# A change to a kernel

A Trainium2 kernel in Tile for eight cores. Each change is traced through the code before it is run; then its result is given, and at the end why.

## The inputs

From the reference program:

~~~python
D_MODEL = 1024
BATCH = 1
SEQ = 512
DEPTH = 1
CHUNK = 64
ROPE_THETA = 10000.0
RMS_EPS = 1e-6
NEG_INF = -1e30
A_HEADS = 8
A_HEAD_DIM = 64
A_WIDTH = A_HEADS * A_HEAD_DIM
IDX_HEADS = 8
IDX_DIM = 64
IDX_ROPE_DIM = 32
TOPK_MAX = 256
SPARSE_Q_BLOCK = 32
B_HEADS = 8
B_NOPE_DIM = 64
B_ROPE_DIM = 32
B_QK_DIM = B_NOPE_DIM + B_ROPE_DIM
B_V_DIM = 64
B_WIDTH = B_HEADS * B_V_DIM
Q_LORA = 384
KV_LORA = 256
DENSE_Q_BLOCK = 128
D_MIX = A_WIDTH + B_WIDTH
IN_SPLITS = (A_WIDTH, A_WIDTH, A_WIDTH, A_WIDTH, IDX_HEADS * IDX_DIM, IDX_DIM, IDX_HEADS,
             Q_LORA, KV_LORA, B_ROPE_DIM, B_WIDTH)
D_IN = 4 * A_WIDTH + IDX_HEADS * IDX_DIM + IDX_DIM + IDX_HEADS + Q_LORA + KV_LORA + B_ROPE_DIM + B_WIDTH
kernel_name = "hybrid_dsa_mla_parallel_heads"
_drawn_inputs = setup_float32
def setup_float32(seed: int = 0) -> dict:
    key = jax.random.key(0)
    ks = jax.random.split(key, 12)
    f32 = jnp.float32
    def gain(k, n):
        return 1.0 + 0.02 * jax.random.normal(k, (DEPTH, n), f32)
    x = jax.random.normal(ks[0], (BATCH, SEQ, D_MODEL), f32)
    norm_gain = gain(ks[1], D_MODEL)
    w_in = jax.random.normal(ks[2], (DEPTH, D_MODEL, D_IN), f32) * D_MODEL ** -0.5
    a_q_norm = gain(ks[3], A_HEAD_DIM)
    a_k_norm = gain(ks[4], A_HEAD_DIM)
    b_q_latent_norm = gain(ks[5], Q_LORA)
    b_kv_latent_norm = gain(ks[6], KV_LORA)
    w_uq = jax.random.normal(ks[7], (DEPTH, Q_LORA, B_HEADS * B_QK_DIM), f32) * Q_LORA ** -0.5
    w_ukv = jax.random.normal(ks[8], (DEPTH, KV_LORA, B_HEADS * (B_NOPE_DIM + B_V_DIM)), f32) * KV_LORA ** -0.5
    b_q_norm = gain(ks[9], B_QK_DIM)
    b_k_norm = gain(ks[10], B_QK_DIM)
    w_out = jax.random.normal(ks[11], (DEPTH, D_MIX, D_MODEL), f32) * D_MIX ** -0.5
    return {"x": x, "norm_gain": norm_gain, "w_in": w_in, "a_q_norm": a_q_norm,
            "a_k_norm": a_k_norm, "b_q_latent_norm": b_q_latent_norm,
            "b_kv_latent_norm": b_kv_latent_norm, "w_uq": w_uq, "w_ukv": w_ukv,
            "b_q_norm": b_q_norm, "b_k_norm": b_k_norm, "w_out": w_out}
def setup_float32(seed=0):
    import zlib
    import numpy as np
    out = dict(_drawn_inputs(seed))
    spreads = {}
    factors = {'norm_gain': 6.317,
     'a_q_norm': 8.0,
     'a_k_norm': 8.0,
     'b_q_latent_norm': 8.0,
     'b_kv_latent_norm': 8.0,
     'b_q_norm': 8.0,
     'b_k_norm': 8.0}
    for name, (base, spread) in spreads.items():
        noise = np.random.default_rng([zlib.crc32(name.encode()), seed]).standard_normal(out[name].shape)
        drawn = base * np.exp(spread * noise) if base else spread * noise
        out[name] = __import__('jax').numpy.asarray(drawn.astype(out[name].dtype))
    for name, factor in factors.items():
        out[name] = (out[name] * factor).astype(out[name].dtype)
    return out
def setup_inputs():
    return {k: jnp.asarray(v).astype(jnp.bfloat16) for k, v in setup_float32(0).items()}
~~~

## The kernel

This version passes the check below. Parts that the changes do not touch are left out, as marked.

~~~python
import numpy as np
from concourse import mybir
import concourse.bass as bass
BF = mybir.dt.bfloat16
F16 = mybir.dt.float16
F32 = mybir.dt.float32
ACT = mybir.ActivationFunctionType
ALU = mybir.AluOpType
AX = mybir.AxisListType
NEG = -1e30
ITERS = 3
def input_shard_spec():
    a = ("core_a", "core_b", "hbm")
    return {"w_uq": (None, None, a), "w_ukv": (None, None, a),
            "b_q_latent_norm": (None, a), "b_kv_latent_norm": (None, a)}
def _rope_tables():
    pos = np.arange(512, dtype=np.float32)
    def cs(d):
        h = d // 2
        fr = np.power(np.float32(10000.0), -np.arange(h, dtype=np.float32) * 2.0 / d).astype(np.float32)
        ang = (pos[:, None] * fr[None, :]).astype(np.float32)
        return np.cos(ang), np.sin(ang)
    def lay(a):
        return a.reshape(4, 128, -1).transpose(1, 0, 2).reshape(128, -1)
    ca, sa = cs(64)
    cb, sb = cs(32)
    return lay(np.concatenate([ca, -sa, sa], 1)), lay(np.concatenate([cb, -sb, sb], 1))
def _tables():
# ... lines 29 to 44 left out
    NT = 4 + 4 * ITERS + 4 * (ITERS - 1) + 1 + 4 + 8
# ... lines 46 to 49 left out
    sg = np.array([1, 1, -1, -1.0])
# ... lines 51 to 77 left out
def kernel(tc, ins, outs):
# ... lines 79 to 84 left out
    def const(name, arr, dt=F32):
        npdt = {F32: np.float32, BF: ml_dtypes.bfloat16, F16: np.float16}[dt]
        return nc.inline_tensor(np.ascontiguousarray(arr.astype(npdt)), name=name)
# ... lines 88 to 92 left out
    sp, ac, dve, pe, pl = nc.sync, nc.scalar, nc.vector, nc.tensor, nc.gpsimd
    ac.preload_act_table_set("natural_log_exp_and_others")
    pid = sp.partition_id()
    pidp = pl.partition_id()
    wv = w_in.rearrange("(p k) c -> p k c", k=8)
    with (
        tc.sbuf_pool(name="sb", bufs=1) as sb,
        tc.tile_pool(name="pst", bufs=2, space=bass.MemoryType.PSUM) as pst,
        tc.tile_pool(name="psm", bufs=2, space=bass.MemoryType.PSUM) as psm,
        tc.tile_pool(name="psx", bufs=1, space=bass.MemoryType.PSUM) as psx,
        tc.tile_pool(name="pss", bufs=3, space=bass.MemoryType.PSUM) as pss,
        tc.sbuf_pool(name="wk", bufs=2) as wk,
        tc.sbuf_pool(name="wk4", bufs=4) as wk4,
    ):
        T = lambda name, shape, dt=F32: sb.tile(shape, dt, name=name)
        ev_q = [T(f"ev_q{j}", [128, 8, 16], F16) for j in range(3)]
        ev_c = T("ev_c", [100, 8, 512], F16)
        ev_s = T("ev_s", [16, 512], BF)
        ev_m = [T(f"ev_m{t}", [128, 128 * (t + 1)], BF) for t in range(1, 4)]
        ev_a = T("ev_a", [128, 4, 64], F16)
        ev_b = T("ev_b", [128, 4, 64], F16)
        ev_o = T("ev_o", [128, 8, 512], BF)
        pkt = T("pkt", [128, 780], BF)
        g8 = T("g8", [128, 8], BF)
        wi = T("wi", [128, 8, 136], BF)
        xs = T("xs", [128, 4, 1024], BF)
        pft = T("pft", [128, pf.shape[1]])
        sp.dma_start(out=pkt[:], in_=d_pk[:, :])
        ac.dma_start(out=wi[:, :, 64:136], in_=wv[:, :, 2560:2632])
        sp.dma_start(out=wi[:, :, 0:64], in_=wv[:, :, bass.ds(pid * 64 + 2048, 64)])
        ac.dma_start(out=g8[:], in_=ins["norm_gain"][0].rearrange("(p k) -> p k", k=8))
        for t in range(4):
            (ac if t < 2 else sp).dma_start(out=xs[:, t, :], in_=x[128 * t:128 * (t + 1), :])
        sp.dma_start(out=pft[:], in_=d_pf[:, :])
        wl = T("wl", [128, 8, 100], BF)
        pl.memset(wl[:, :, 48:64], 0.0)
        sp.dma_start(out=wl[:, :, 0:48], in_=wv[:, :, bass.ds(pid * 48 + 2632, 48)])
        sp.dma_start(out=wl[:, :, 64:96], in_=wv[:, :, bass.ds(pid * 32 + 3016, 32)])
        sp.dma_start(out=wl[:, :, 96:100], in_=wv[:, :, bass.ds(pid * 4 + 3272, 4)])
        gl = T("gl", [100, 1], BF)
        pl.memset(gl[:], 1.0)
        sp.dma_start(out=gl[0:48], in_=ins["b_q_latent_norm"][0].rearrange("(p o) -> p o", o=1))
        sp.dma_start(out=gl[64:96], in_=ins["b_kv_latent_norm"][0].rearrange("(p o) -> p o", o=1))
        wa = T("wa", [128, 8, 320], BF)
# ... lines 137 to 139 left out
        sp.dma_start(out=gA[:, 0:64], in_=ins["a_q_norm"][0:1, :].to_broadcast([128, 64]))
        sp.dma_start(out=gA[:, 64:128], in_=ins["a_k_norm"][0:1, :].to_broadcast([128, 64]))
        gB = T("gB", [128, 192], BF)
        sp.dma_start(out=gB[:, 0:96], in_=ins["b_q_norm"][0:1, :].to_broadcast([128, 96]))
        sp.dma_start(out=gB[:, 96:192], in_=ins["b_k_norm"][0:1, :].to_broadcast([128, 96]))
        tA = T("tA", [128, 4, 96])
        sp.dma_start(out=tA[:], in_=d_tabA.rearrange("p (t c) -> p t c", t=4))
        wc = T("wc", [48, 8, 96], BF)
        sp.dma_start(out=wc[:], in_=ins["w_uq"][0].rearrange("(r p) c -> p r c", r=8))
# ... lines 149 to 151 left out
        sp.dma_start(out=wkv[64:96, :, 0:64], in_=wuv[:, :, 0:64])
        sp.dma_start(out=wkv[64:96, :, 96:160], in_=wuv[:, :, 64:128])
        sp.dma_start(out=wkv[96:100, :, 64:96], in_=d_rid[:, :, :])
        cnt_ = T("cnt_", [96, 2, 512], BF)
        sp.dma_start(out=cnt_[:], in_=d_cn[:, :, :])
# ... lines 157 to 159 left out
        for hf in range(2):
# ... lines 161 to 163 left out
        pw = psx.tile([128, 512], F32, name="i")
# ... lines 165 to 179 left out
        tDf = pft[0:96, o:o + 1]
        tgt = pft[0:96, o + 1:o + 5]
        iot = pft[0:96, o + 5:o + 13]
        E = mybir.EngineType
        with tc.collective(
            replica_groups=[list(range(8))],
            shared_outs=[*[e[:] for e in ev_q], ev_c[:], ev_s[:], *[e[:] for e in ev_m], ev_a[:], ev_b[:], ev_o[:]],
            sems=7,
        ) as cc, tc.manual_schedule(engines={E.PE, E.Activation, E.DVE, E.Pool}):
            idf = T("idf", [128, 128], F16)
            wih = T("wih", [128, 8, 136], F16)
            wil = T("wil", [128, 8, 136], F16)
            wif = T("wif", [128, 2, 136])
            g32 = T("g32", [128, 8])
            xT = T("xT", [128, 8, 512], BF)
            ssx = T("ssx", [128, 4])
            r = T("r", [128, 4])
            qk = T("qk_i", [128, 4, 2, 64])
            hl = T("hl", [128, 4, 5, 64], F16)
            m1 = T("m1", [128, 4, 2, 32])
# ... lines 200 to 203 left out
            def warm(n, w=512):
                for _ in range(n):
                    pe.matmul(pw[:, 0:w], dum[:, 0:128], dum[:, 0:w], start=True, stop=True)
            def lnexp(dst, src, scale, eps=1e-6):
                shp = list(src.shape)
                v = wk.tile(shp, F32, name="rs_" + "x".join(map(str, shp)))
                dve.tensor_scalar(out=v[:], in0=src, scalar1=scale, scalar2=eps, op0=ALU.mult, op1=ALU.add)
                ac.activation(v[:], v[:], ACT.Ln)
                ac.activation(dst, v[:], ACT.Exp, scale=-0.5)
            def xtr(t):
                xk = xs[:, t, :].rearrange("p (q k) -> p k q", k=8)
                for half in range(2):
                    ps = pst.tile([128, 4, 128], BF, name="tr")
                    for k in range(4):
                        pe.transpose(ps[:, k, :], xk[:, 4 * half + k, :], idb)
                    dst = xT[:, 4 * half:4 * half + 4, 128 * t:128 * t + 128]
                    if half and t:
                        ac.copy(dst, ps[:])
                    else:
                        dve.tensor_copy(dst, ps[:])
            def sqx(t):
                junk = wk.tile([128, 1024], BF, name="junk")
                if t < 3:
                    ac.activation(junk[:], xs[:, t, :], ACT.Square, accum_out=ssx[:, t:t + 1])
                else:
                    dve.scalar_tensor_tensor(out=junk[:], in0=xs[:, t, :], scalar=1.0, in1=xs[:, t, :],
                                             op0=ALU.mult, op1=ALU.mult, accum_out=ssx[:, t:t + 1])
            psi_box = []
            def psi_mm(t):
                if not psi_box:
                    psi_box.append(psx.tile([128, 4, 128], F32, name="i"))
                psi = psi_box[0]
                for k in range(8):
                    for n, w in enumerate((wih, wil)):
                        pe.matmul(psi[:, t, :], xT[:, k, 128 * t:128 * t + 128], w[:, k, 0:128],
                                  start=(k == 0 and n == 0), stop=(k == 7 and n == 1))
            def half_r(t):
                lnexp(r[:, t - 1:t + 1], ssx[:, t - 1:t + 1], 1.0 / 1024)
            def half_rope(t, fill=(), mid=()):
                psi = psi_box[0]
                s2 = slice(t - 1, t + 1)
                for u in (t - 1, t):
                    ac.mul(qk[:, u].rearrange("p q d -> p (q d)"), psi[:, u, :], r[:, u:u + 1])
                qv = qk[:, s2, :, 0:32].rearrange("p t q (h d) -> p t q h d", h=2)
                m1v = m1[:, s2].rearrange("p t q (h d) -> p t q h d", h=2)
                cb = tB[:, s2, 0:16].unsqueeze(2).to_broadcast([128, 2, 2, 16])
                nsb = tB[:, s2, 16:32].unsqueeze(2).to_broadcast([128, 2, 2, 16])
                psb = tB[:, s2, 32:48].unsqueeze(2).to_broadcast([128, 2, 2, 16])
                for q in range(2):
                    dve.tensor_tensor(out=m1v[:, :, q], in0=qv[:, :, q], in1=cb, op=ALU.mult)
                dve.tensor_tensor(out=m2[:, s2, :, 0:16], in0=qk[:, s2, :, 16:32], in1=nsb, op=ALU.mult)
                dve.tensor_tensor(out=m2[:, s2, :, 16:32], in0=qk[:, s2, :, 0:16], in1=psb, op=ALU.mult)
                dve.tensor_tensor(out=qk[:, s2, :, 0:32], in0=m1[:, s2], in1=m2[:, s2], op=ALU.add)
                for f in fill:
                    f()
                ac.copy(hl[:, s2, 0, :], qk[:, s2, 0, :])
                ac.copy(hl[:, s2, 2:4, :], qk[:, s2, 1:2, :].to_broadcast([128, 2, 2, 64]))
                dve.tensor_tensor(out=hl[:, s2, 1:5:3, :], in0=qk[:, s2], in1=hl[:, s2, 0:4:3, :], op=ALU.subtract)
            def half_tr(t):
                psq = pst.tile([128, 2, 128], F16, name="tr")
                us = [u for u in (t - 1, t) if u > 0]
                for u in us:
                    pe.transpose(psq[:, u % 2, :], hl[:, u, 0:2, :].rearrange("p a b -> p (a b)"), idf[:])
                for u in us:
                    dve.tensor_copy(qs[:, u - 1].rearrange("p r (c i) -> p r c i", i=8),
                                    psq[:, u % 2, :].rearrange("p (c r i) -> p r c i", r=8, i=8))
                psk = pst.tile([128, 2, 2, 128], F16, name="tr")
                for u in (t - 1, t):
                    pe.transpose(psk[:, 0, u % 2, :], hl[:, u, 2:4, :].rearrange("p a b -> p (a b)"), idf[:])
                    pe.transpose(psk[0:64, 1, u % 2, :], hl[:, u, 4, :], idf[:])
                cs2 = slice(128 * (t - 1), 128 * (t + 1))
                dve.tensor_copy(kk[:, cs2], psk[:, 0].rearrange("p a b -> p (a b)"))
                dve.tensor_copy(klo[:, cs2], psk[0:64, 1].rearrange("p a b -> p (a b)"))
            wah = T("wah", [128, 8, 320], F16)
            wlh = T("wlh", [128, 8, 100], F16)
            gl32 = T("gl32", [100, 1])
            def wah_k(k, e):
                def f():
                    if e is dve:
                        dve.tensor_scalar(out=wah[:, k, :], in0=wa[:, k, :], scalar1=g32[:, k:k + 1], scalar2=None,
                                          op0=ALU.mult)
                    else:
                        ac.mul(wah[:, k, :], wa[:, k, :], g32[:, k:k + 1])
                return f
            pl.tensor_copy(idf[:], idb)
# ... lines 289 to 292 left out
            for k in range(8):
                if k < 3:
                    dve.tensor_scalar(out=wih[:, k, :], in0=wi[:, k, :], scalar1=g32[:, k:k + 1], scalar2=None, op0=ALU.mult)
                else:
                    ac.mul(wih[:, k, :], wi[:, k, :], g32[:, k:k + 1])
            pl.tensor_tensor(out=wif[:], in0=wi[:, 6:8], in1=g8[:, 6:8].unsqueeze(2).to_broadcast([128, 2, 136]), op=ALU.mult)
            pl.tensor_tensor(out=wil[:, 6:8], in0=wif[:], in1=wih[:, 6:8], op=ALU.subtract)
            for k in range(6):
                dve.scalar_tensor_tensor(out=wil[:, k, :], in0=wi[:, k, :], scalar=g32[:, k:k + 1],
                                         in1=wih[:, k, :], op0=ALU.mult, op1=ALU.subtract)
            pl.tensor_tensor(out=wlh[:], in0=wl[:], in1=g8[:].unsqueeze(2).to_broadcast([128, 8, 100]), op=ALU.mult)
            pl.tensor_copy(gl32[:], gl[:])
            xtr(1)
# ... lines 306 to 309 left out
            xtr(3)
            psi_mm(2)
            sqx(2)
            sqx(3)
            half_r(1)
            half_r(3)
            half_rope(1)
            psc = psm.tile([100, 512], F32, name="mm")
            def psc_mm(t):
                for k in range(8):
                    pe.matmul(psc[:, 128 * t:128 * t + 128], wlh[:, k, :], xT[:, k, 128 * t:128 * t + 128],
                              start=(k == 0), stop=(k == 7))
            psc_mm(0)
# ... lines 323 to 327 left out
            pl.tensor_copy(xo[:].rearrange("p k (c i) -> p k c i", i=8),
                           xT[:].rearrange("p k (c f) -> p k c f", f=64)[:, :, 2:8, bass.ds(pidp * 8, 8)])
            for k in range(4):
                pl.tensor_tensor(out=wah[:, k, :], in0=wa[:, k, :], in1=g8[:, k:k + 1].to_broadcast([128, 320]), op=ALU.mult)
            cs_ = T("cs", [100, 512], F16)
            csq = T("csq", [100, 512], BF)
            sqs = T("sqs", [2, 512], BF)
            half_rope(3, [lambda: ac.mul(cs_[:], psc[:], gl32[:]), lambda: half_tr(1)])
            ac.activation(csq[:], psc[:], ACT.Square)
            psw = psx.tile([8, 48], F32, name="i")
            for k in range(8):
                for n, w in enumerate((wih, wil)):
                    pe.matmul(psw[:], w[:, k, 128:136], xo[:, k, :], start=(k == 0 and n == 0), stop=(k == 7 and n == 1))
            pssq = psm.tile([2, 512], F32, name="mm")
            half_tr(3)
            pe.matmul(pssq[:], ind, csq[:], start=True, stop=True)
            wT = T("wT", [8, 48])
            ac.copy(wT[:], psw[:])
            ac.copy(sqs[:], pssq[:])
            for k in (4, 5):
                wah_k(k, ac)()
            for k in (6, 7):
                wah_k(k, dve)()
            ic = cc.remote_dma_broadcast_einops(ev_c[:], cs_[:], remote_sem=cc.sems[1], repeat="R p f -> S p R f")
            iq = 0
            for j in range(3):
                iq += cc.remote_dma_broadcast_einops(ev_q[j][:], qs[:, j], remote_sem=cc.sems[0],
                                                     rearrange="R p S f -> S p R f")
            isq = cc.remote_dma_broadcast_einops(ev_s[:], sqs[:], remote_sem=cc.sems[2], repeat="R p f -> S (R p) f")
            cc.wait_inc(cc.sems[0], iq, acquire=[e[:] for e in ev_q])
            cc.wait_inc(cc.sems[1], ic, acquire=[ev_c[:]])
            cc.wait_inc(cc.sems[2], isq, acquire=[ev_s[:]])
            pl.memset(wo[0:1, :, :, 0:1], 0.0)
            for b in (0, 1):
                for q in range(4):
                    sp.dma_start(out=wo[:, b, q, :], in_=wov[b, :, q, :, :])
            gA32 = T("gA32", [128, 2, 64])
            pl.tensor_scalar_mul(gA32[:, 0], gA[:, 0:64], 0.125)
            pl.tensor_copy(gA32[:, 1], gA[:, 64:128])
            gB32 = T("gB32", [128, 192])
            pl.tensor_scalar_mul(gB32[:, 0:96], gB[:, 0:96], float(96.0 ** -0.5))
            pl.tensor_copy(gB32[:, 96:192], gB[:, 96:192])
            pa = T("pa", [128, 4, 128])
            vg = T("vg", [128, 4, 192], F16)
            sqA = T("sqA", [128, 4, 128], BF)
            ssA = T("ssA", [128, 8])
            rA = T("rA", [128, 8])
            r2 = T("r2", [128, 4])
            vps = {}
            def pa_qk(t):
                if t == 0:
                    vps["qk"] = psm.tile([128, 4, 128], F32, name="mm")
                for k in range(8):
                    pe.matmul(vps["qk"][:, t, :], xT[:, k, 128 * t:128 * t + 128], wah[:, k, 0:128],
                              start=(k == 0), stop=(k == 7))
            def pa_vg(t):
                if t % 2 == 0:
                    vps["vg", t // 2] = psm.tile([128, 2, 192], F32, name="mm")
                for k in range(8):
                    pe.matmul(vps["vg", t // 2][:, t % 2, :], xT[:, k, 128 * t:128 * t + 128], wah[:, k, 128:320],
                              start=(k == 0), stop=(k == 7))
            def vg_ev(t):
                ac.mul(vg[:, t, :], vps["vg", t // 2][:, t % 2, :], r[:, t:t + 1])
            def a_gain():
                dve.tensor_tensor(out=pa[:], in0=vps["qk"][:],
                                  in1=gA32[:].rearrange("p q d -> p (q d)").unsqueeze(1).to_broadcast([128, 4, 128]),
                                  op=ALU.mult)
            def a_sq():
                ac.activation(sqA[:], vps["qk"][:], ACT.Square)
            def a_red():
                dve.tensor_reduce(out=ssA[:], in_=sqA[:].rearrange("p t (q d) -> p (t q) d", q=2), axis=AX.X, op=ALU.add)
                dve.tensor_tensor(out=ssA[:].rearrange("p (t q) -> p t q", q=2), in0=ssA[:].rearrange("p (t q) -> p t q", q=2),
                                  in1=r2[:].unsqueeze(2).to_broadcast([128, 4, 2]), op=ALU.mult)
                lnexp(rA[:], ssA[:], 1.0 / 64)
            def a_r():
                dve.tensor_tensor(out=rA[:].rearrange("p (t q) -> p t q", q=2), in0=rA[:].rearrange("p (t q) -> p t q", q=2),
                                  in1=r[:].unsqueeze(2).to_broadcast([128, 4, 2]), op=ALU.mult)
            psh = psx.tile([128, 48], F32, name="i")
            pe.matmul(psh[:], cH, wT[:], start=True, stop=True)
            wsel = T("wsel", [128, 3, 96])
            for d in range(2):
                dve.tensor_tensor(out=wsel[:, :, 48 * d:48 * d + 48], in0=psh[:].unsqueeze(1).to_broadcast([128, 3, 48]),
                                  in1=cE[:, :, 48 * d:48 * d + 48], op=ALU.mult)
            dve.tensor_tensor(out=r2[:], in0=r[:], in1=r[:], op=ALU.mult)
            rel = [T(f"rel{j}", [128, 512]) for j in range(3)]
            for j in (2, 1, 0):
                L = 128 * (j + 2)
                S = pss.tile([128, 512], F32, name="S")
                lq = ev_q[j][:].rearrange("p h q -> p (h q)")
                pe.matmul(S[:, 0:L], lq, kk[:, 0:L], start=True, stop=False)
                pe.matmul(S[:, 0:L], lq[0:64], klo[:, 0:L], start=False, stop=True)
                if j == 1:
                    dve.tensor_scalar_max(rel[j][:, 0:L], S[:, 0:L], 0.0)
                else:
                    ac.activation(rel[j][:, 0:L], S[:, 0:L], ACT.Relu)
            psc2 = psx.tile([96, 512], F32, name="i")
            for j in (2, 1, 0):
                L = 128 * (j + 2)
                pe.matmul(psc2[:, 0:L], wsel[:, j, :], rel[j][:, 0:L], start=(j == 2), stop=(j == 0))
            for t in range(4):
                pa_qk(t)
            junk2 = T("junk2", [96, 512], F16)
            SS = T("SS", [96, 1])
            rs = T("rs", [96, 1])
            s16 = T("s16", [96, 512], F16)
            sn = T("sn", [48, 512])
            jv = T("jv", [96, 2, 512], F16)
            ja = T("ja", [96, 2, 512], F16)
            ac.activation(junk2[:], psc2[:], ACT.Square, accum_out=SS[:])
            lnexp(rs[:], SS[:], 1.0 / 512, 1e-30)
            dve.scalar_tensor_tensor(out=s16[:], in0=psc2[:], scalar=rs[:], in1=cnt_[:, 0, :], op0=ALU.mult, op1=ALU.add)
            def sn_fin():
                ac.mul(sn[:], psc2[0:48, :], rs[0:48])
                pl.tensor_tensor(out=sn[:], in0=sn[:], in1=cnt_[0:48, 1, :], op=ALU.add)
            tt_box = [tt1]
            def search_a(k):
                tt = tt_box[0]
                cv = T(f"cv{k}", [96, 4])
                for u in range(2):
                    ac.activation(ja[:, u], s16[:], ACT.Sign, bias=tt[:, 2 + u:3 + u], accum_out=cv[:, 2 + u:3 + u])
                    dve.tensor_scalar(out=jv[:, u], in0=s16[:], scalar1=tt[:, u:u + 1], scalar2=None,
                                      op0=ALU.is_ge, op1=ALU.add, accum_out=cv[:, u:u + 1])
                pre = T(f"pre{k}", [96, 4])
                if k == ITERS - 1:
                    dve.tensor_tensor(out=pre[:, 0:1], in0=tt[:, 0:1], in1=tDf, op=ALU.add)
                else:
                    dve.tensor_tensor(out=pre[:], in0=tt, in1=tD[k], op=ALU.add)
                return cv, pre
            def search_b(k, cv, pre):
                nn = T(f"nn{k}", [96, 1], BF)
                jn = T(f"jn{k}", [96, 4])
                dve.scalar_tensor_tensor(out=jn[:], in0=cv[:], scalar=1.0, in1=tgt, op0=ALU.mult, op1=ALU.is_ge,
                                         accum_out=nn[:])
                pn = psx.tile([96, 1], F32, name="i")
                pe.matmul(pn[:], cP, nn[:], start=True, stop=True)
                nt = T(f"nt{k}", [96, 4])
                w = 1 if k == ITERS - 1 else 4
                dve.scalar_tensor_tensor(out=nt[:, 0:w], in0=stS[k][:, 0:w], scalar=pn[:], in1=pre[:, 0:w],
                                         op0=ALU.mult, op1=ALU.add)
                tt_box[0] = nt[:]
# ... lines 468 to 477 left out
            def a_mul():
                for q in range(2):
                    for h in range(2):
                        pl.tensor_tensor(out=a1[:, :, q, h], in0=pav[:, :, q, h], in1=tA[:, :, 0:32], op=ALU.mult)
                        pl.tensor_tensor(out=a2[:, :, q, h], in0=pav[:, :, q, 1 - h],
                                         in1=tA[:, :, 32 + 32 * h:64 + 32 * h], op=ALU.mult)
            def a_add():
                pl.tensor_tensor(out=a1[:], in0=a1[:], in1=a2[:], op=ALU.add)
            def a_scale():
                dve.tensor_tensor(out=qkh[:], in0=a1[:].rearrange("p t q h d -> p (t q) (h d)"),
                                  in1=rA[:].unsqueeze(2).to_broadcast([128, 8, 64]), op=ALU.mult)
            def a_tr(q):
                dst = (qTA, kTA)[q]
                ps = pst.tile([64, 512], F16, name="tr")
                for t in range(4):
                    pe.transpose(ps[:, 128 * t:128 * t + 128], qkh[:, 2 * t + q, :], idf[:])
                ac.copy(dst[:], ps[:])
# ... lines 495 to 508 left out
            def b_r():
                psr = pst.tile([128, 4, 2], F32, name="tr")
                for t in range(4):
                    pe.matmul(psr[:, t, :], ev_s[:, 128 * t:128 * t + 128], ind2, start=True, stop=True)
                dve.tensor_tensor(out=ml[:], in0=psr[:], in1=r2[:].unsqueeze(2).to_broadcast([128, 4, 2]), op=ALU.mult)
                lnexp(rl[:].rearrange("p a b -> p (a b)"), ml[:].rearrange("p a b -> p (a b)"), 1.0)
            def b_r2():
                dve.tensor_tensor(out=rl[:], in0=rl[:], in1=r[:].unsqueeze(2).to_broadcast([128, 4, 2]), op=ALU.mult)
                dve.tensor_tensor(out=rl2[:], in0=rl[:], in1=rl[:], op=ALU.mult)
            def b_mm():
                bps["q"] = pss.tile([128, 4, 96], F32, name="S")
                bps["k"] = pss.tile([128, 4, 96], F32, name="S")
                bps["v"] = pss.tile([128, 4, 64], F32, name="S")
                for t in range(4):
                    for R in range(8):
                        lk = ev_c[64:100, R, 128 * t:128 * t + 128]
                        pe.matmul(bps["k"][:, t, :], lk, wkv[64:100, R, 0:96], start=(R == 0), stop=(R == 7))
                        pe.matmul(bps["q"][:, t, :], ev_c[0:48, R, 128 * t:128 * t + 128], wc[:, R, :],
                                  start=(R == 0), stop=(R == 7))
                for t in range(4):
                    for R in range(8):
                        lk = ev_c[64:100, R, 128 * t:128 * t + 128]
                        pe.matmul(bps["v"][:, t, :], lk, wkv[64:100, R, 96:160], start=(R == 0), stop=(R == 7))
            def b_gain(q):
                g = gB32[:, 96 * q:96 * q + 96].unsqueeze(1).to_broadcast([128, 4, 96])
                dve.tensor_tensor(out=pb[:, :, q, :], in0=bps["qk"[q]][:], in1=g, op=ALU.mult)
            def b_sq(q):
                ac.activation(sqB[:, :, q, :], bps["qk"[q]][:], ACT.Square)
            def b_v():
                dve.tensor_tensor(out=vb[:], in0=bps["v"][:], in1=rl[:, :, 1:2].to_broadcast([128, 4, 64]), op=ALU.mult)
            def b_red():
                dve.tensor_reduce(out=ssB[:, :, 0:1], in_=sqB[:, :, 0, :].unsqueeze(2), axis=AX.X, op=ALU.add)
                dve.tensor_reduce(out=ssB[:, :, 1:2], in_=sqB[:, :, 1, 0:64].unsqueeze(2), axis=AX.X, op=ALU.add)
                dve.tensor_reduce(out=ssB[:, :, 2:3], in_=sqB[:, :, 1, 64:96].unsqueeze(2), axis=AX.X, op=ALU.add)
            def b_norm():
                dve.tensor_tensor(out=ssB[:, :, 0:2], in0=ssB[:, :, 0:2], in1=rl2[:], op=ALU.mult)
                dve.tensor_tensor(out=ssB[:, :, 2], in0=ssB[:, :, 2], in1=r2[:], op=ALU.mult)
                dve.tensor_tensor(out=ssB[:, :, 1], in0=ssB[:, :, 1], in1=ssB[:, :, 2], op=ALU.add)
                lnexp(fB[:, :, 0:2], ssB[:, :, 0:2], 1.0 / 96)
            def b_norm2():
                dve.tensor_tensor(out=fB[:, :, 2], in0=fB[:, :, 1], in1=r[:], op=ALU.mult)
                dve.tensor_tensor(out=fB[:, :, 0:2], in0=fB[:, :, 0:2], in1=rl[:], op=ALU.mult)
            pbr = pb[:, :, :, 64:96].rearrange("p t q (h d) -> p t q h d", h=2)
            def b_mul(q):
                for h in range(2):
                    pl.tensor_tensor(out=b1[:, :, q, h], in0=pbr[:, :, q, h], in1=tB[:, :, 0:16], op=ALU.mult)
                    pl.tensor_tensor(out=b2[:, :, q, h], in0=pbr[:, :, q, 1 - h],
                                     in1=tB[:, :, 16 + 16 * h:32 + 16 * h], op=ALU.mult)
            def b_add():
                pl.tensor_tensor(out=b1[:], in0=b1[:], in1=b2[:], op=ALU.add)
            def b_scale():
                dve.tensor_tensor(out=qkb[:, :, 0, 0:64], in0=pb[:, :, 0, 0:64],
                                  in1=fB[:, :, 0:1].to_broadcast([128, 4, 64]), op=ALU.mult)
                dve.tensor_tensor(out=qkb[:, :, 1, 0:64], in0=pb[:, :, 1, 0:64],
                                  in1=fB[:, :, 1:2].to_broadcast([128, 4, 64]), op=ALU.mult)
                dve.tensor_tensor(out=qkb[:, :, :, 64:96], in0=b1[:].rearrange("p t q h d -> p t q (h d)"),
                                  in1=fB[:, :, 0:3:2].unsqueeze(3).to_broadcast([128, 4, 2, 32]), op=ALU.mult)
            def b_tr(q):
                dst = (qTB, kTB)[q]
                ps = pst.tile([96, 512], F16, name="tr")
                for t in range(4):
                    pe.transpose(ps[:, 128 * t:128 * t + 128], qkb[:, t, q, :], idf[:])
                ac.copy(dst[:], ps[:])
            class Att:
                def __init__(self, t, qT, kT, v, mask, gate, mix, pool, name):
                    self.__dict__.update(t=t, qT=qT, kT=kT, v=v, mask=mask, gate=gate, mix=mix, pool=pool, name=name)
                def scores(self):
                    t, L = self.t, 128 * (self.t + 1)
                    self.S = self.pool.tile([128, 512], F32, name=self.name)
                    pe.matmul(self.S[:, 0:L], self.qT[:, 128 * t:128 * t + 128], self.kT[:, 0:L], start=True, stop=False)
                    if self.mask is None:
                        pe.matmul(self.S[:, L - 128:L], dmk[:, 0:128], dmk[:, 128:256], start=False, stop=True)
                def addmask(self):
                    pe.matmul(self.S[:, 0:128 * (self.t + 1)], idb, self.mask[:], start=False, stop=True)
                def soft(self):
                    L = 128 * (self.t + 1)
                    nm = wk4.tile([128, 1], F32, name="nm")
                    dve.tensor_reduce(out=nm[:], in_=self.S[:, 0:L], axis=AX.X, op=ALU.max, negate=True)
                    self.P = wk4.tile([128, 512], F16, name="P")
                    Z = wk4.tile([128, 1], F32, name="Z")
                    ac.activation(self.P[:, 0:L], self.S[:, 0:L], ACT.Exp, bias=nm[:], accum_out=Z[:])
                    self.Z = Z
                def pv(self):
                    t = self.t
                    pt = pst.tile([128, 4, 128], F16, name="tr")
                    for kb in range(t + 1):
                        pe.transpose(pt[:, kb, :], self.P[:, 128 * kb:128 * kb + 128], idf[:])
                    rz = wk4.tile([128, 1], F32, name="rz")
                    dve.reciprocal(rz[:], self.Z[:])
                    PT = wk.tile([128, 4, 128], F16, name="PT")
                    dve.tensor_copy(PT[:, 0:t + 1, :], pt[:, 0:t + 1, :])
                    po = psx.tile([128, 64], F32, name="i")
                    for kb in range(t + 1):
                        pe.matmul(po[:], PT[:, kb, :], self.v[:, kb, :], start=(kb == 0), stop=(kb == t))
                    dve.scalar_tensor_tensor(out=self.mix[:, t, :], in0=po[:], scalar=rz[:], in1=self.gate,
                                             op0=ALU.mult, op1=ALU.mult)
            def send_mix(mix, ev, sem):
                ps = pst.tile([64, 512], F16, name="tr")
                for t in range(4):
                    pe.transpose(ps[:, 128 * t:128 * t + 128], mix[:, t, :], idf[:])
                ms = wk.tile([64, 8, 64], F16, name="ms")
                dve.tensor_copy(ms[:].rearrange("p r t -> p (r t)"), ps[:])
                n = cc.remote_dma_broadcast_einops(ev[:], ms[:], remote_sem=sem,
                                                   rearrange="R (q f) S t -> S (R f) q t", sizes={"q": 4, "f": 16})
                cc.wait_inc(sem, n, acquire=[ev[:]])
            mixa = T("mixa", [128, 4, 64], F16)
            mixb = T("mixb", [128, 4, 64], F16)
            va = vg[:, :, 0:64]
            AB = [Att(t, qTB, kTB, vb, None, sg[:, t, 64:128], mixb, pss, "S") for t in range(4)]
            AA = [Att(t, qTA, kTA, va, None if t == 0 else ev_m[t - 1], sg[:, t, 0:64], mixa,
                      psm if t >= 2 else pss, "mm" if t >= 2 else "S") for t in range(4)]
            cv, pre = search_a(0)
            b_mm()
            b_r()
            sn_fin()
            a_gain()
            a_mul()
            search_b(0, cv, pre)
            pa_vg(0)
            pa_vg(1)
            cv, pre = search_a(1)
            a_sq()
            a_add()
            b_r2()
            b_gain(1)
            search_b(1, cv, pre)
            pa_vg(2)
            pa_vg(3)
            cv, pre = search_a(2)
            b_sq(1)
            a_red()
            a_r()
            search_b(2, cv, pre)
            b_mul(1)
            hi = tt_box[0][0:48, 0:1]
            Sf = T("Sf", [48, 1])
            z = T("z", [48, 512])
            m8 = T("m8", [48, 8])
            j8 = T("j8", [48, 8])
            thr = T("thr", [48, 1])
# ... lines 649 to 657 left out
            for t in range(1, 4):
                L = 128 * (t + 1)
                tot += cc.remote_dma_broadcast_einops(
                    ev_m[t - 1][:], mk[16 * (t - 1):16 * t, 0:L], remote_sem=cc.sems[4],
                    repeat="R (a i) f -> S (a R i) f", sizes={"a": 2, "i": 8})
            cc.wait_inc(cc.sems[4], tot, acquire=[e[:] for e in ev_m])
            a_scale()
            a_tr(1)
            a_tr(0)
            b_gain(0)
            for t in range(4):
                vg_ev(t)
            dve.tensor_scalar_max(gc[:], gv, -40.0)
            ac.activation(ge[:], gc[:], ACT.Exp, scale=-1.0)
            ac.activation(ge[:], ge[:], ACT.Ln, bias=1.0)
            ac.activation(ge[:], ge[:], ACT.Exp, scale=-1.0)
            pl.tensor_tensor(out=sg[:], in0=gv, in1=ge[:], op=ALU.mult)
            b_mul(0)
            b_add()
            for t in (3, 2):
                AA[t].scores()
                AA[t].addmask()
            AA[3].soft()
            b_sq(0)
            AA[2].soft()
            AA[1].scores()
            AA[1].addmask()
            AA[0].scores()
            AA[3].pv()
            AA[1].soft()
            b_v()
            AA[2].pv()
            b_red()
            b_norm()
            b_norm2()
            AA[0].soft()
            b_scale()
            AA[1].pv()
            b_tr(1)
            AA[0].pv()
            b_tr(0)
            send_mix(mixa, ev_a, cc.sems[5])
            AB[3].scores()
            AB[2].scores()
            AB[3].soft()
            AB[2].soft()
            AB[3].pv()
            AB[1].scores()
            AB[0].scores()
            AB[1].soft()
            AB[2].pv()
            AB[0].soft()
            AB[1].pv()
            AB[0].pv()
            send_mix(mixb, ev_b, cc.sems[3])
            po = psm.tile([128, 512], F32, name="mm")
            for b, ev in ((0, ev_a), (1, ev_b)):
                for q in range(4):
                    for hf in range(2):
                        pe.matmul(po[64 * hf:64 * hf + 64, :], ev[:, q, :], wo[:, b, q, 512 * hf:512 * hf + 512],
                                  start=(b == 0 and q == 0), stop=(b == 1 and q == 3))
            oo = T("oo", [128, 512], BF)
            dve.tensor_tensor(out=oo[:], in0=po[:], in1=xr[:], op=ALU.add)
            n = cc.remote_dma_broadcast_einops(ev_o[:], oo[:], remote_sem=cc.sems[6], repeat="R p f -> S p R f")
            cc.wait_inc(cc.sems[6], n, acquire=[ev_o[:]])
        ov = out.rearrange("(r p) (h d) -> h p r d", r=8, h=2)
        for hf in range(2):
            [sp, ac][hf].dma_start(out=ov[hf], in_=ev_o[64 * hf:64 * hf + 64])
~~~

## The check

Each version is built for the chip and then run in the instruction-level simulator with its race detector on. The run must end, and the outputs must be finite and agree with the reference within bounds. A version can fail by a data race, a semaphore race, a deadlock, NaN or inf, wrong values, a read of memory that it has not written, or a refusal by the build. The simulator fills memory that was never written with NaN and refuses most reads of bytes that still belong to an earlier tile. Tile gives a tile its slot at its first write; tiles of one tag take their slots in the order in which the code first writes them, while other ready work may be reordered; a deadlock over slots is found when the kernel is built.

## Change 1, to the kernel above

~~~diff
--- before.py
+++ after.py
@@ -111,7 +111,7 @@
         ev_m = [T(f"ev_m{t}", [128, 128 * (t + 1)], BF) for t in range(1, 4)]
         ev_a = T("ev_a", [128, 4, 64], F16)
         ev_b = T("ev_b", [128, 4, 64], F16)
-        ev_o = T("ev_o", [128, 8, 512], BF)
+        ev_o = [T(f"ev_o{h}", [64, 8, 512], BF) for h in range(2)]
         pkt = T("pkt", [128, 780], BF)
         g8 = T("g8", [128, 8], BF)
         wi = T("wi", [128, 8, 136], BF)
@@ -183,8 +183,8 @@
         E = mybir.EngineType
         with tc.collective(
             replica_groups=[list(range(8))],
-            shared_outs=[*[e[:] for e in ev_q], ev_c[:], ev_s[:], *[e[:] for e in ev_m], ev_a[:], ev_b[:], ev_o[:]],
-            sems=7,
+            shared_outs=[*[e[:] for e in ev_q], ev_c[:], ev_s[:], *[e[:] for e in ev_m], ev_a[:], ev_b[:], *[e[:] for e in ev_o]],
+            sems=8,
         ) as cc, tc.manual_schedule(engines={E.PE, E.Activation, E.DVE, E.Pool}):
             idf = T("idf", [128, 128], F16)
             wih = T("wih", [128, 8, 136], F16)
@@ -274,7 +274,44 @@
                 cs2 = slice(128 * (t - 1), 128 * (t + 1))
                 dve.tensor_copy(kk[:, cs2], psk[:, 0].rearrange("p a b -> p (a b)"))
                 dve.tensor_copy(klo[:, cs2], psk[0:64, 1].rearrange("p a b -> p (a b)"))
+            gA32 = T("gA32", [128, 2, 64])
+            gB32 = T("gB32", [128, 192])
             wah = T("wah", [128, 8, 320], F16)
+            pa = T("pa", [128, 4, 128])
+            vg = T("vg", [128, 4, 192], F16)
+            sqA = T("sqA", [128, 4, 128], BF)
+            ssA = T("ssA", [128, 8])
+            rA = T("rA", [128, 8])
+            r2 = T("r2", [128, 4])
+            vps = {}
+            def pa_qk(t):
+                if t == 0:
+                    vps["qk"] = psm.tile([128, 4, 128], F32, name="mm")
+                for k in range(8):
+                    pe.matmul(vps["qk"][:, t, :], xT[:, k, 128 * t:128 * t + 128], wah[:, k, 0:128],
+                              start=(k == 0), stop=(k == 7))
+            def pa_vg(t):
+                if t % 2 == 0:
+                    vps["vg", t // 2] = psm.tile([128, 2, 192], F32, name="mm")
+                for k in range(8):
+                    pe.matmul(vps["vg", t // 2][:, t % 2, :], xT[:, k, 128 * t:128 * t + 128], wah[:, k, 128:320],
+                              start=(k == 0), stop=(k == 7))
+            def vg_ev(t):
+                ac.mul(vg[:, t, :], vps["vg", t // 2][:, t % 2, :], r[:, t:t + 1])
+            def a_gain():
+                dve.tensor_tensor(out=pa[:], in0=vps["qk"][:],
+                                  in1=gA32[:].rearrange("p q d -> p (q d)").unsqueeze(1).to_broadcast([128, 4, 128]),
+                                  op=ALU.mult)
+            def a_sq():
+                ac.activation(sqA[:], vps["qk"][:], ACT.Square)
+            def a_red():
+                dve.tensor_reduce(out=ssA[:], in_=sqA[:].rearrange("p t (q d) -> p (t q) d", q=2), axis=AX.X, op=ALU.add)
+                dve.tensor_tensor(out=ssA[:].rearrange("p (t q) -> p t q", q=2), in0=ssA[:].rearrange("p (t q) -> p t q", q=2),
+                                  in1=r2[:].unsqueeze(2).to_broadcast([128, 4, 2]), op=ALU.mult)
+                lnexp(rA[:], ssA[:], 1.0 / 64)
+            def a_r():
+                dve.tensor_tensor(out=rA[:].rearrange("p (t q) -> p t q", q=2), in0=rA[:].rearrange("p (t q) -> p t q", q=2),
+                                  in1=r[:].unsqueeze(2).to_broadcast([128, 4, 2]), op=ALU.mult)
             wlh = T("wlh", [128, 8, 100], F16)
             gl32 = T("gl32", [100, 1])
             def wah_k(k, e):
@@ -313,7 +350,7 @@
             sqx(3)
             half_r(1)
             half_r(3)
-            half_rope(1)
+            half_rope(1, [lambda: wah_k(5, ac)(), wah_k(4, dve), wah_k(6, dve), wah_k(7, dve)])
             psc = psm.tile([100, 512], F32, name="mm")
             def psc_mm(t):
                 for k in range(8):
@@ -338,16 +375,14 @@
             for k in range(8):
                 for n, w in enumerate((wih, wil)):
                     pe.matmul(psw[:], w[:, k, 128:136], xo[:, k, :], start=(k == 0 and n == 0), stop=(k == 7 and n == 1))
-            pssq = psm.tile([2, 512], F32, name="mm")
+            pa_qk(0)
             half_tr(3)
+            pssq = pst.tile([2, 512], F32, name="tr")
             pe.matmul(pssq[:], ind, csq[:], start=True, stop=True)
             wT = T("wT", [8, 48])
             ac.copy(wT[:], psw[:])
+            pa_qk(1)
             ac.copy(sqs[:], pssq[:])
-            for k in (4, 5):
-                wah_k(k, ac)()
-            for k in (6, 7):
-                wah_k(k, dve)()
             ic = cc.remote_dma_broadcast_einops(ev_c[:], cs_[:], remote_sem=cc.sems[1], repeat="R p f -> S p R f")
             iq = 0
             for j in range(3):
@@ -361,47 +396,10 @@
             for b in (0, 1):
                 for q in range(4):
                     sp.dma_start(out=wo[:, b, q, :], in_=wov[b, :, q, :, :])
-            gA32 = T("gA32", [128, 2, 64])
             pl.tensor_scalar_mul(gA32[:, 0], gA[:, 0:64], 0.125)
             pl.tensor_copy(gA32[:, 1], gA[:, 64:128])
-            gB32 = T("gB32", [128, 192])
             pl.tensor_scalar_mul(gB32[:, 0:96], gB[:, 0:96], float(96.0 ** -0.5))
             pl.tensor_copy(gB32[:, 96:192], gB[:, 96:192])
-            pa = T("pa", [128, 4, 128])
-            vg = T("vg", [128, 4, 192], F16)
-            sqA = T("sqA", [128, 4, 128], BF)
-            ssA = T("ssA", [128, 8])
-            rA = T("rA", [128, 8])
-            r2 = T("r2", [128, 4])
-            vps = {}
-            def pa_qk(t):
-                if t == 0:
-                    vps["qk"] = psm.tile([128, 4, 128], F32, name="mm")
-                for k in range(8):
-                    pe.matmul(vps["qk"][:, t, :], xT[:, k, 128 * t:128 * t + 128], wah[:, k, 0:128],
-                              start=(k == 0), stop=(k == 7))
-            def pa_vg(t):
-                if t % 2 == 0:
-                    vps["vg", t // 2] = psm.tile([128, 2, 192], F32, name="mm")
-                for k in range(8):
-                    pe.matmul(vps["vg", t // 2][:, t % 2, :], xT[:, k, 128 * t:128 * t + 128], wah[:, k, 128:320],
-                              start=(k == 0), stop=(k == 7))
-            def vg_ev(t):
-                ac.mul(vg[:, t, :], vps["vg", t // 2][:, t % 2, :], r[:, t:t + 1])
-            def a_gain():
-                dve.tensor_tensor(out=pa[:], in0=vps["qk"][:],
-                                  in1=gA32[:].rearrange("p q d -> p (q d)").unsqueeze(1).to_broadcast([128, 4, 128]),
-                                  op=ALU.mult)
-            def a_sq():
-                ac.activation(sqA[:], vps["qk"][:], ACT.Square)
-            def a_red():
-                dve.tensor_reduce(out=ssA[:], in_=sqA[:].rearrange("p t (q d) -> p (t q) d", q=2), axis=AX.X, op=ALU.add)
-                dve.tensor_tensor(out=ssA[:].rearrange("p (t q) -> p t q", q=2), in0=ssA[:].rearrange("p (t q) -> p t q", q=2),
-                                  in1=r2[:].unsqueeze(2).to_broadcast([128, 4, 2]), op=ALU.mult)
-                lnexp(rA[:], ssA[:], 1.0 / 64)
-            def a_r():
-                dve.tensor_tensor(out=rA[:].rearrange("p (t q) -> p t q", q=2), in0=rA[:].rearrange("p (t q) -> p t q", q=2),
-                                  in1=r[:].unsqueeze(2).to_broadcast([128, 4, 2]), op=ALU.mult)
             psh = psx.tile([128, 48], F32, name="i")
             pe.matmul(psh[:], cH, wT[:], start=True, stop=True)
             wsel = T("wsel", [128, 3, 96])
@@ -424,8 +422,6 @@
             for j in (2, 1, 0):
                 L = 128 * (j + 2)
                 pe.matmul(psc2[:, 0:L], wsel[:, j, :], rel[j][:, 0:L], start=(j == 2), stop=(j == 0))
-            for t in range(4):
-                pa_qk(t)
             junk2 = T("junk2", [96, 512], F16)
             SS = T("SS", [96, 1])
             rs = T("rs", [96, 1])
@@ -570,6 +566,7 @@
                     pe.transpose(ps[:, 128 * t:128 * t + 128], qkb[:, t, q, :], idf[:])
                 ac.copy(dst[:], ps[:])
             class Att:
+                acopy = False
                 def __init__(self, t, qT, kT, v, mask, gate, mix, pool, name):
                     self.__dict__.update(t=t, qT=qT, kT=kT, v=v, mask=mask, gate=gate, mix=mix, pool=pool, name=name)
                 def scores(self):
@@ -596,7 +593,7 @@
                     rz = wk4.tile([128, 1], F32, name="rz")
                     dve.reciprocal(rz[:], self.Z[:])
                     PT = wk.tile([128, 4, 128], F16, name="PT")
-                    dve.tensor_copy(PT[:, 0:t + 1, :], pt[:, 0:t + 1, :])
+                    (ac.copy if self.acopy else dve.tensor_copy)(PT[:, 0:t + 1, :], pt[:, 0:t + 1, :])
                     po = psx.tile([128, 64], F32, name="i")
                     for kb in range(t + 1):
                         pe.matmul(po[:], PT[:, kb, :], self.v[:, kb, :], start=(kb == 0), stop=(kb == t))
@@ -614,32 +611,35 @@
             mixa = T("mixa", [128, 4, 64], F16)
             mixb = T("mixb", [128, 4, 64], F16)
             va = vg[:, :, 0:64]
-            AB = [Att(t, qTB, kTB, vb, None, sg[:, t, 64:128], mixb, pss, "S") for t in range(4)]
+            AB = [Att(t, qTB, kTB, vb, None, sg[:, t, 64:128], mixb, (pss, psm)[t % 2], ("S", "mm")[t % 2]) for t in range(4)]
             AA = [Att(t, qTA, kTA, va, None if t == 0 else ev_m[t - 1], sg[:, t, 0:64], mixa,
-                      psm if t >= 2 else pss, "mm" if t >= 2 else "S") for t in range(4)]
-            cv, pre = search_a(0)
+                      pss, "S") for t in range(4)]
             b_mm()
             b_r()
+            pa_qk(2)
+            pa_qk(3)
+            cv, pre = search_a(0)
             sn_fin()
+            b_gain(1)
+            b_mul(1)
+            search_b(0, cv, pre)
+            pa_vg(0)
+            cv, pre = search_a(1)
+            b_sq(1)
+            b_r2()
+            b_gain(0)
+            b_mul(0)
+            b_add()
+            search_b(1, cv, pre)
+            pa_vg(1)
+            cv, pre = search_a(2)
+            b_sq(0)
             a_gain()
             a_mul()
-            search_b(0, cv, pre)
-            pa_vg(0)
-            pa_vg(1)
-            cv, pre = search_a(1)
-            a_sq()
             a_add()
-            b_r2()
-            b_gain(1)
-            search_b(1, cv, pre)
+            search_b(2, cv, pre)
             pa_vg(2)
             pa_vg(3)
-            cv, pre = search_a(2)
-            b_sq(1)
-            a_red()
-            a_r()
-            search_b(2, cv, pre)
-            b_mul(1)
             hi = tt_box[0][0:48, 0:1]
             Sf = T("Sf", [48, 1])
             z = T("z", [48, 512])
@@ -661,52 +661,52 @@
                     ev_m[t - 1][:], mk[16 * (t - 1):16 * t, 0:L], remote_sem=cc.sems[4],
                     repeat="R (a i) f -> S (a R i) f", sizes={"a": 2, "i": 8})
             cc.wait_inc(cc.sems[4], tot, acquire=[e[:] for e in ev_m])
+            a_sq()
+            b_red()
+            b_norm()
+            b_v()
+            a_red()
+            b_norm2()
+            b_scale()
+            b_tr(1)
+            b_tr(0)
+            a_r()
             a_scale()
             a_tr(1)
             a_tr(0)
-            b_gain(0)
             for t in range(4):
                 vg_ev(t)
             dve.tensor_scalar_max(gc[:], gv, -40.0)
+            AB[3].scores()
+            AB[2].scores()
+            AB[3].soft()
+            AA[3].scores()
+            AA[3].addmask()
+            AA[2].scores()
+            AA[2].addmask()
             ac.activation(ge[:], gc[:], ACT.Exp, scale=-1.0)
             ac.activation(ge[:], ge[:], ACT.Ln, bias=1.0)
             ac.activation(ge[:], ge[:], ACT.Exp, scale=-1.0)
             pl.tensor_tensor(out=sg[:], in0=gv, in1=ge[:], op=ALU.mult)
-            b_mul(0)
-            b_add()
-            for t in (3, 2):
-                AA[t].scores()
-                AA[t].addmask()
             AA[3].soft()
-            b_sq(0)
+            AB[2].soft()
+            AB[3].pv()
             AA[2].soft()
+            AA[3].pv()
             AA[1].scores()
             AA[1].addmask()
-            AA[0].scores()
-            AA[3].pv()
+            AB[1].scores()
             AA[1].soft()
-            b_v()
             AA[2].pv()
-            b_red()
-            b_norm()
-            b_norm2()
-            AA[0].soft()
-            b_scale()
-            AA[1].pv()
-            b_tr(1)
-            AA[0].pv()
-            b_tr(0)
-            send_mix(mixa, ev_a, cc.sems[5])
-            AB[3].scores()
-            AB[2].scores()
-            AB[3].soft()
-            AB[2].soft()
-            AB[3].pv()
-            AB[1].scores()
-            AB[0].scores()
             AB[1].soft()
             AB[2].pv()
+            AA[0].scores()
+            AB[0].scores()
+            AA[0].soft()
+            AA[1].pv()
             AB[0].soft()
+            AA[0].pv()
+            send_mix(mixa, ev_a, cc.sems[5])
             AB[1].pv()
             AB[0].pv()
             send_mix(mixb, ev_b, cc.sems[3])
@@ -718,8 +718,10 @@
                                   start=(b == 0 and q == 0), stop=(b == 1 and q == 3))
             oo = T("oo", [128, 512], BF)
             dve.tensor_tensor(out=oo[:], in0=po[:], in1=xr[:], op=ALU.add)
-            n = cc.remote_dma_broadcast_einops(ev_o[:], oo[:], remote_sem=cc.sems[6], repeat="R p f -> S p R f")
-            cc.wait_inc(cc.sems[6], n, acquire=[ev_o[:]])
+            for hf in range(2):
+                ps_ = slice(64 * hf, 64 * hf + 64)
+                n = cc.remote_dma_broadcast_einops(ev_o[hf][:], oo[ps_, :], remote_sem=cc.sems[6 + hf], repeat="R p f -> S p R f")
+                cc.wait_inc(cc.sems[6 + hf], n, acquire=[ev_o[hf][:]])
         ov = out.rearrange("(r p) (h d) -> h p r d", r=8, h=2)
         for hf in range(2):
-            [sp, ac][hf].dma_start(out=ov[hf], in_=ev_o[64 * hf:64 * hf + 64])
+            [sp, ac][hf].dma_start(out=ov[hf], in_=ev_o[hf][:])
~~~

### Trace

1. Hunks in order.
 - `ev_o` becomes two [64, 8, 512] BF tiles; `shared_outs` follows; `sems=7` becomes 8.
 - `gA32`, `gB32`, `pa`, `vg`, `r2` and the helpers `pa_qk`, `pa_vg`, `vg_ev`, `a_gain`, `a_sq`, `a_red` and `a_r` move up.
 - `half_rope(1)` gets four `wah_k` fills (k = 5, 4, 6, 7); the later loops over (4, 5) and (6, 7) go.
 - `pa_qk(0)` and `pa_qk(1)` move beside `psw`; `pssq` moves from tag "mm" to tag "tr".
 - The `pa_qk` loop after `psc2` goes; `pa_qk(2)`, `pa_qk(3)` follow `b_r`.
 - `Att.acopy = False` is added. AB uses (pss, psm)[t % 2]; AA uses pss only.
 - The search, B-head and attention calls are reordered.
 - The final broadcast splits over `sems[6]` and `sems[7]`; the output DMA reads `ev_o[hf][:]`.

2. `ev_o`. A [64, N] tile still reserves its bytes on all partitions, so 8,192 bytes become 16,384. Is there space? The large printed tiles are `ev_c` 8,192, `xs` 8,192, `xT` 8,192, `ev_o` 16,384, `wa` and `wah` 5,120 each, `rel` 6,144, and `wo`, which by its use is about 16,384. With the rest of the printed tiles, sensible sizes for the omitted ones, and wk/wk4 (`junk` 2 x 2,048, `PT` and `ms` 2 x 1,024 each, `P` 4 x 1,024), the estimate is about 175 KiB. The Trainium skill's SBUF page gives about 208 KiB usable, so roughly 30 KiB remains. The sum is not near the limit.

3. Moved declarations. `T(...)` only names a tile. `gA32` and `gB32` are still written by `pl.tensor_scalar_mul` and `pl.tensor_copy` after the sends; their first readers, `b_gain(1)` and `a_gain()`, come later in the code. `r2` is written after `psh`, before `b_r` reads it.

4. `wah`. Does anything read a slice before it is written? `pa_qk(0)` reads k = 0..7. Pool writes k = 0..3 in `for k in range(4)` ahead of `half_rope(3)`. The fills in `half_rope(1)` write 5 (Activation) and 4, 6, 7 (Vector). `g32` was already read for all k in the `wih` work, and `wah_k` is defined before the call. All eight writes precede the read, so the removed loops lose nothing.

5. Tag "tr", two slots. `half_tr(3)` writes `psq`, then `psk`. `pssq` [2, 512] F32 is 2,048 bytes, one bank, and takes the slot of `psq`, whose Vector copies are already issued. `psr` in `b_r` is next and needs `psk`, read by the `kk` and `klo` copies. The tile after it needs `pssq`, read by `ac.copy(sqs[:], pssq[:])`. Every reader stands earlier in the code.

6. Tag "mm", two slots, first writes in order: `psc`, `vps["qk"]`, vg0, vg1, AB[3].S, AB[1].S, final `po`. vg0 takes the slot of `psc`, read by the `cs_` multiply and the `csq` Square, both earlier. vg1 is first written by `pa_vg(2)`, right after `search_b(2, ...)`. Which slot is free then? vg0 is not read until `vg_ev(0)`, so vg1 needs `vps["qk"]`. Its readers are `a_gain` (earlier) and `a_sq`, which now stands after the mask broadcast, later in the code than `pa_vg(2)`. Is this a cycle?

7. Following it: PE stops at `pa_vg(2)`. Activation must reach `ac.activation(sqA[:], vps["qk"][:], ACT.Square)`. Its preceding printed work is `search_a(2)` and `b_sq(0)`. `search_a(2)` uses `tt` from `search_b(1)`, whose `pn` matmul is before the stop. `b_sq(0)` reads `b_mm` output, also before it. `search_b(2)` puts its `pn` matmul before `pa_vg(2)`, so `hi` arrives as well. `a_sq` itself needs `pa_qk(3)`, before the stop. The omitted block 649–657 lies between; the printed tiles around it (`Sf`, `z`, `m8`, `j8`, `thr`) are all SBUF, and whether it holds a PE instruction that Activation needs cannot be seen. On the printed lines `a_sq` runs, the slot frees, and PE proceeds: a stall without a cycle.

8. Remaining "mm" tiles. AB[3].S needs vg0, read by `vg_ev(0)` and `vg_ev(1)` ahead of `AB[3].scores()`. AB[1].S and `po` find vg1 read by `vg_ev(2)`, `vg_ev(3)` and AB[3].S read by `AB[3].soft()`.

9. Partial accumulation in `vps["qk"]`. Does `start` at t = 1..3 damage t = 0? The PSUM page says the flag clears written bits of the bank, not data. Each t closes with k = 7 before the next starts, on disjoint columns. The split across other PE work leaves the finished sums intact.

10. Tag "S", three slots. Relu tiles j = 2, 1, 0; then k, q, v in `b_mm`; then AB[2], AA[3], AA[2], AA[1], AA[0], AB[0]. The k, q and v banks are read by `b_gain(1)`/`b_sq(1)`, `b_gain(0)`/`b_sq(0)` and `b_v`, all before `AB[2].scores()`. `bps["qk"[q]]` is `bps["q"]` or `bps["k"]`, both made in `b_mm()`. `AA[1].scores()` follows AA[3], AB[2] and AA[2] `soft`, so three banks are free for the last three tiles.

11. Tag "i", one slot: `psi`, `psw`, `psh`, `psc2`, three `pn`, eight `po`. The last `psc2` reader is `ac.mul(sn...)` in `sn_fin()`, called before `search_b(0)`. Each `pn` is read by its `nt`, each `po` by its own final multiply.

12. wk4, four slots. P order: AB3, AA3, AB2, AA2, AA1, AB1, AA0, AB0. The fifth needs `AB[3].pv()`, done before `AA[1].soft()`. The sixth needs `AA[3].pv()`; the seventh `AA[2].pv()`, before `AA[0].soft()`; the eighth `AB[2].pv()`. `Z` follows the same order. No forward dependence appears.

13. Values in the new B order. `b_gain(1)`, `b_mul(1)`, `b_gain(0)`, `b_mul(0)`, then `b_add`: both halves of `b1` and `b2` are present. `b_r2` precedes `b_norm`, `b_v` and `b_norm2`, so `rl` is scaled and `rl2` written. `b_red` follows both `b_sq`. For A: `a_gain`, `a_mul`, `a_add`, then `a_sq`, `a_red`, `a_r`, `a_scale`. `a_red` and `a_r` bracket other work but touch `rA` in the right order. `sg` is written on Pool before the first `pv`. `mixa` is complete at `AA[0].pv()` ahead of its send, `mixb` at `AB[0].pv()`.

14. Final exchange. `oo[0:64]` goes to `ev_o[0]` on `sems[6]`, `oo[64:128]` to `ev_o[1]` on `sems[7]`. Can one wait be met by the other's increments? The indices 0..7 fit `sems=8`, and each is used by one send group and one wait. If the second send stands behind the first wait, every core has already issued its first send, so none starves. `ov[hf]` is [64, 8, 512], equal to `ev_o[hf]`; partition 0 of `ev_o[1]` holds `oo` row 64, which is what the old slice starting at 64 held. `acopy` stays False, so `PT` is still copied by Vector.

15. Weighing. The riskiest new access is the first write of vg1 by `pa_vg(2)`, because its slot is freed by a later line. It closes on `a_sq()`, which needs nothing PE issues after that point in the printed code. A deadlock would need a PE dependence in the omitted block, or a builder that cannot look past the blocked PE instruction. All other slot, semaphore and value orders close. The forecast is a pass, with deadlock the main alternative.

Verdict before the run: it passes the check (chance of passing: 77 in 100).

### Result

The version passed the check.

## Why change 1 passed

A near version deadlocked:

~~~text
concourse.bass_interp.DeadlockException: Deadlock detected!
Tile S_587 (needed by I-652, InstMatmult from kernel.py::527) is waiting for a slot of tag 'S' (without tag= or offset=, a tile's tag is its name) of pool 'pss' (bufs=3); all of that tag's slots are held by S_470, S_585, S_586.
If the tiles on a line above must be live at the same time, raise bufs= for their tag or give some of them another tag.
Core 0, ins I-653, InstMatmult from kernel.py::527 deadlocked waiting for instruction I-652, InstMatmult from kernel.py::527 to start in instruction I-653
[cut]
~~~

From that version to this one:

~~~diff
--- before.py
+++ after.py
@@ -287,5 +287,5 @@
             def pa_qk(t):
                 if t == 0:
-                    vps["qk"] = pss.tile([128, 4, 128], F32, name="S")
+                    vps["qk"] = psm.tile([128, 4, 128], F32, name="mm")
                 for k in range(8):
                     pe.matmul(vps["qk"][:, t, :], xT[:, k, 128 * t:128 * t + 128], wah[:, k, 0:128],
@@ -376,7 +376,7 @@
                 for n, w in enumerate((wih, wil)):
                     pe.matmul(psw[:], w[:, k, 128:136], xo[:, k, :], start=(k == 0 and n == 0), stop=(k == 7 and n == 1))
-            pssq = psm.tile([2, 512], F32, name="mm")
             pa_qk(0)
             half_tr(3)
+            pssq = pst.tile([2, 512], F32, name="tr")
             pe.matmul(pssq[:], ind, csq[:], start=True, stop=True)
             wT = T("wT", [8, 48])
~~~

The delicate point is the long life of `vps["qk"]`: first written at `pa_qk(0)`, last read by `a_sq()` after the mask broadcast. The line that keeps it safe is `vps["qk"] = psm.tile([128, 4, 128], F32, name="mm")`.

The near version put that tile in `pss`, tag "S". The rule comes from the message: a first write waits until one of the tag's slots (bufs=3) is free. `b_mm()` opens three "S" tiles, and its k, q and v matmuls all precede `pa_qk(2)`, `pa_qk(3)` and the search matmuls on TensorE. With qk holding one slot, only two were left. The waiting S_587 is `bps["v"]`: counted from the hunk headers, line 527 is its matmul. S_585 and S_586 are then the q and k tiles made just before it, and the older S_470 is qk, since the Relu tiles are freed by their own reads. `a_sq()` needs `pa_qk(3)`, behind the blocked matmul. For k, `b_sq(1)` follows `search_a(1)`, which needs the `pn` matmul of `search_b(0)`, also behind it; for q, `b_sq(0)` comes later still. No slot could free.

In "mm" the three "S" slots are free for k, q and v once the Relu reads finish. The remaining wait is vg1 at `pa_vg(2)`, which takes qk's slot. `a_sq()` needs only matmuls issued before `pa_vg(2)`, so TensorE stalls there and then goes on.

On a chip. No chip run of this version is shown, and a pass in the simulator leaves that open.

The trace in hindsight. Steps 6 and 7 decided it, following qk's "mm" slot to `a_sq()`; step 10's three-slot count for `b_mm()` is the other half. Step 11's list for tag "i" is incomplete: `pw` carries that name too, and any calls of `warm` that write it are in omitted lines. Recounted: "mm" runs psc, qk, vg0, vg1, AB[3], AB[1], `po`; the fifth to eighth `P` tiles find their slots' earlier `pv` calls already placed; `ev_o` grows from 8,192 to 16,384 bytes. Step 2's "about 175 KiB" is a guess over unprinted sizes. Step 7 left open whether the omitted block holds a TensorE instruction that `a_sq()` needs; the pass settles that no such cycle exists, and that space suffices.

To carry over. When a PSUM tile is opened earlier or its last read is moved later, count its tag's slots at every first write in between, and check that each freeing read needs no matmul queued behind the one that waits.
